# A change to a kernel

A Trainium2 kernel in Tile for eight cores. Each change is traced through the code before it is run; then its result is given, and at the end why.

## The inputs

From the reference program:

~~~python
D_MODEL = 1024
BATCH = 1
SEQ = 256
DEPTH = 2
CTX_LEN = 256
GRID_W = 64
N_MIXERS = 4
ALPHA = (2 * DEPTH) ** 0.25
BETA = (8 * DEPTH) ** -0.25
LN_EPS = 1e-5
ATT_HEADS = 8
ATT_HEAD_DIM = D_MODEL // (2 * ATT_HEADS)
ROPE_THETA = 10000.0
Q_BLOCK = 128
POOL_WINDOWS = (2, 4, 8, 16)
POOL_GROUP = D_MODEL // len(POOL_WINDOWS)
FFT_GROUPS = 4
FFT_GROUP = D_MODEL // FFT_GROUPS
HY_BANDS = 16
HY_EMB = 2 * HY_BANDS + 1
HY_FILTER_HIDDEN = 64
HY_TARGET = 1e-2
HY_FAST = 0.3
HY_SLOW = 1.5
N_EXPERTS = 16
N_GROUPS = 4
EXPERTS_PER_GROUP = N_EXPERTS // N_GROUPS
TOP_K = 2
D_EXPERT = 1024
MOE_BLOCK = 256
kernel_name = "hybrid_diffusion_interleaved_moe_trunk"
~~~

The reference program's inputs, by name, type and shape, before any split over the cores:

~~~text
x: bfloat16 [1, 256, 1024]
c: bfloat16 [1, 1024]
ctx: bfloat16 [1, 256, 1024]
c_ctx: bfloat16 [1024]
mod_w: bfloat16 [2, 1024, 6144]
mod_b: bfloat16 [2, 6144]
ln_g: bfloat16 [2, 2, 1024]
ln_b: bfloat16 [2, 2, 1024]
attn_wqkv: bfloat16 [1, 1024, 3072]
attn_wo: bfloat16 [1, 1024, 1024]
attn_lam: bfloat16 [1, 4, 64]
attn_subln: bfloat16 [1, 128]
pool_w: bfloat16 [1, 4, 256, 256]
pool_scale: bfloat16 [1, 1024]
fnet_w: bfloat16 [0, 1024, 1024]
fnet_b: bfloat16 [0, 1024]
hy_win: bfloat16 [0, 1024, 3072]
hy_bin: bfloat16 [0, 3072]
hy_conv_w: bfloat16 [0, 3, 3072]
hy_conv_b: bfloat16 [0, 3072]
hy_f1: bfloat16 [0, 33, 64]
hy_fb1: bfloat16 [0, 64]
hy_f2: bfloat16 [0, 64, 64]
hy_fb2: bfloat16 [0, 64]
hy_f3: bfloat16 [0, 64, 2048]
hy_freq: bfloat16 [0, 64]
hy_skip: bfloat16 [0, 1024]
hy_wo: bfloat16 [0, 1024, 1024]
hy_bo: bfloat16 [0, 1024]
router_w: bfloat16 [1024, 16]
router_b: bfloat16 [16]
moe_wg: bfloat16 [2, 16, 1024, 1024]
moe_wu: bfloat16 [2, 16, 1024, 1024]
moe_wd: bfloat16 [2, 16, 1024, 1024]
~~~

## The kernel

This version passes the check below.

~~~python
import math
import numpy as np
import ml_dtypes
from concourse import mybir
import concourse.bass as bass
S8 = ("core_a", "core_b", "hbm")
GROUPS = [list(range(8))]
BF = mybir.dt.bfloat16
HF = mybir.dt.float16
F32 = mybir.dt.float32
I32 = mybir.dt.int32
ALU = mybir.AluOpType
ACTF = mybir.ActivationFunctionType
AX = mybir.AxisListType
PE_E, ACT_E, DVE_E, SP_E, POOL_E = mybir.EngineType.PE, mybir.EngineType.Activation, mybir.EngineType.DVE, mybir.EngineType.SP, mybir.EngineType.Pool
C = 64
DEPTH = 4
ALPHA = 4 ** 0.25
EPS = 1e-5
LAM_INIT = 0.8 - 0.6 * math.exp(0.0)
def input_shard_spec():
    return {
        "c": (None, S8),
        "c_ctx": (S8,),
        "mod_w": (None, S8, None),
        "attn_wo": (None, S8, None),
        "moe_wg": (None, S8, None, None),
        "moe_wu": (None, S8, None, None),
        "moe_wd": (None, S8, None, None),
    }
def _tables():
    bf = ml_dtypes.bfloat16
    t = np.arange(256)
    half = 32
    inv = 10000.0 ** (-np.arange(0, half, 2, dtype=np.float32) / half)
    ar = (t // 64).astype(np.float32)[:, None] * inv
    ac = (t % 64).astype(np.float32)[:, None] * inv
    ang = np.concatenate([ar, ac], axis=-1).T
    rope = np.concatenate([np.cos(ang), np.sin(ang)], axis=1)
    edge = list(range(8)) + list(range(24, 32))
    own = edge + list(range(8, 24))
    pool = np.zeros((8, 128, 2, 4, 32), np.float32)
    for g, win in enumerate((2, 4, 8, 16)):
        A = np.zeros((256, 256), np.float64)
        for q in range(256):
            lo = min(max(q - win // 2, 0), 256)
            hi = min(max(q - win // 2 + win, 0), 256)
            A[q, lo:hi] += 1.0 / (hi - lo)
        for s in range(8):
            rows = A[32 * s:32 * s + 32]
            for r in range(8):
                if r != s:
                    pool[s, 16 * r:16 * r + 16, 0, g, :] = rows[:, [32 * r + t for t in edge]].T
            pool[s, 0:32, 1, g, :] = rows[:, [32 * s + t for t in own]].T
    return rope.astype(np.float16), pool.reshape(8, 128, 256).astype(np.float16)
def kernel(tc, ins, outs):
    nc = tc.nc
    rope_np, pool_np = _tables()
    rope_d = nc.inline_tensor(rope_np, name="k_rope")
    pool_d = nc.inline_tensor(pool_np, name="k_pool")
    V, A, G, PE, SP = nc.vector, nc.scalar, nc.gpsimd, nc.tensor, nc.sync
    cc_box = []
    nsem = [0]
    def exchange(dst, src, **kw):
        cc = cc_box[0]
        recv = cc.sems[nsem[0]]
        nsem[0] += 1
        cc.remote_dma_broadcast_einops(dst, src, remote_sem=recv, **kw)
        cc.wait_inc(recv, 16, acquire=[dst])
    with tc.sbuf_pool(name="sb", bufs=1) as sb, tc.sbuf_pool(name="wp", bufs=29) as wp, tc.psum_pool(name="pp", bufs=8) as pp:
        ea_cm = tc.sbuf_pool(name="ea", bufs=1)
        ea = ea_cm.__enter__()
        cnt = [0]
        def bank(dt=F32):
            cnt[0] += 1
            return pp.tile([128, 512 if dt == F32 else 1024], dt, tag="b", name=f"bk{cnt[0]}")
        def T(shape, dt, name):
            return sb.tile(shape, dt, name=name)
        mAall = T([128, 8, 32], F32, "mAall")
        mBall = T([128, 8, 32], F32, "mBall")
        mCall = T([128, 8, 48], F32, "mCall")
        arecv = [T([128, 8, 64], HF, f"arecv{h}") for h in range(4)]
        has = [T([128, 2, 1024], HF, f"ha{q}") for q in range(2)]
        wrs = [T([128, 2, 2], F32, f"wr{l}") for l in range(2)]
        oall = has[1][:].bitcast(BF).rearrange("p i (r f) -> p (i r) f", f=256)
        shared = [mAall, mBall, mCall, *arecv, has[0], has[1], wrs[0], wrs[1]]
        cc_cm = tc.collective(replica_groups=GROUPS, shared_outs=[t[:] for t in shared], sems=24)
        cc_box.append(cc_cm.__enter__())
        cT = T([128, 2], BF, "cT")
        A.dma_start(out=cT[:, 0:1], in_=ins["c"].rearrange("o p -> p o"))
        bulk = []
        def bulk_dma(out, in_, eng=SP):
            d = eng.dma_start(out=out, in_=in_)
            if len(bulk) >= DEPTH:
                tc.add_manual_dep(d.ins, bulk[-DEPTH].ins.name, mybir.DependencyInfo(mybir.DependencyClass.Sync, mybir.DependencyReason.DATA), reason="bounded DMA queue")
            bulk.append(d)
        def load_mod(l, q):
            w = wp.tile([128, 2048], BF, tag="w", name=f"mw{l}{q}")
            for h in range(2):
                bulk_dma(w[:, 1024 * h:1024 * h + 1024], ins["mod_w"][l][:, 2048 * q + 1024 * h:2048 * q + 1024 * h + 1024], A if l + q < h else SP)
                if l + q + h == 0:
                    SP.dma_start(out=cT[:, 1:2], in_=ins["c_ctx"].rearrange("(p o) -> p o", o=1))
            return w
        def order(inst, prev):
            tc.add_manual_dep(inst.ins, prev.ins.name, mybir.DependencyInfo(mybir.DependencyClass.NoSync, mybir.DependencyReason.SCHED_ONLY), reason="queue order")
            return inst
        def act_set(name, after):
            order(A.preload_act_table_set(name), after)
        mslice = lambda l, j: modw[l][j // 16][:, 128 * (j % 16):128 * (j % 16) + 128]
        ident_t = T([128, 128], BF, "ident")
        ident = ident_t[:]
        modw = [[load_mod(0, 0)], []]
        wo = T([128, 1024], BF, "wo")
        G.dma_start(out=wo[:, 0:512], in_=ins["attn_wo"][0][:, 0:512])
        ones = T([128, 128], BF, "ones")
        G.memset(ones[:], 1.0)
        G.affine_select(out=ident, in_=ones[:], pattern=[[1, 128]], compare_op=ALU.is_equal, fill=0.0, base=0, channel_multiplier=-1)
        xr = wp.tile([128, 2, 1024], BF, tag="w", name="xr")
        cr = wp.tile([128, 2, 1024], BF, tag="w", name="cr")
        mbrow = ea.tile([96, 128], BF, name="mbrow")
        SP.dma_start(out=mbrow[:], in_=ins["mod_b"].rearrange("l (s d) -> (l s) d", d=128))
        SP.dma_start(out=xr[:], in_=ins["x"][0].rearrange("(i p) d -> p i d", p=128))
        lamb = ea.tile([1, 256], BF, name="lamb")
        SP.dma_start(out=lamb[:], in_=ins["attn_lam"].rearrange("o a b -> o (a b)"))
        rope32 = ea.tile([32, 512], HF, name="rope32")
        SP.dma_start(out=rope32[:], in_=rope_d[:, :])
        rows = ea.tile([73, 128], BF, name="rows")
        SP.dma_start(out=rows[0:32], in_=ins["ln_g"].rearrange("l j (k d) -> (l j k) d", d=128))
        SP.dma_start(out=rows[32:64], in_=ins["ln_b"].rearrange("l j (k d) -> (l j k) d", d=128))
        SP.dma_start(out=wo[:, 512:1024], in_=ins["attn_wo"][0][:, 512:1024])
        A.preload_act_table_set("exp_and_others")
        th = T([128, 2], F32, "th")
        ld = A.activation(out=th[:], in_=cT[:], func=ACTF.Tanh, scale=0.5)
        act_set("natural_log_exp_and_others", ld)
        s32 = T([128, 2], F32, "s32")
        V.scalar_tensor_tensor(out=s32[:], in0=th[:], scalar=1.0, in1=cT[:], op0=ALU.add, op1=ALU.mult)
        sc = T([128, 2, 2], HF, "sc")
        V.tensor_copy(sc[:, :, 0], s32[:])
        V.tensor_sub(sc[:, :, 1], s32[:], sc[:, :, 0])
        b = bank()
        for j in range(16):
            PE.matmul(b[:, 4 * j:4 * j + 4], mslice(0, j), sc[:].rearrange("p v h -> p (v h)"), start=True, stop=True)
        mA = T([128, 32], F32, "mA")
        mAi = V.tensor_reduce(out=mA[:], in_=b[:, 0:64].rearrange("p (s h) -> p s h", h=2), axis=AX.X, op=ALU.add)
        exchange(mAall[:], mA[:], repeat="R p f -> S p R f")
        d = SP.dma_start(out=cr[:], in_=ins["ctx"][0].rearrange("(i p) d -> p i d", p=128))
        tc.add_manual_dep(d.ins, mAi.ins.name, mybir.DependencyInfo(mybir.DependencyClass.Sync, mybir.DependencyReason.DATA), reason="the modulation exchange goes first")
        pid = nc.sync.partition_id()
        wqkv = ea.tile([128, 8, 3, 128], BF, name="wqkv")
        for s in range(3):
            SP.dma_start(
                out=wqkv[:, :, s, :],
                in_=ins["attn_wqkv"][0][:, bass.ds(pid * 128 + s * 1024, 128)].rearrange("(k p) f -> p k f", p=128),
            )
        modw[0] += [load_mod(0, 1)]
        modw[0] += [load_mod(0, 2)]
        SP.dma_start(out=rows[64:72], in_=ins["pool_scale"].rearrange("o (k d) -> (o k) d", d=128))
        SP.dma_start(out=rows[72:73], in_=ins["attn_subln"][:, :])
        rbb = T([1, 16], BF, "rbb")
        poolA = T([128, 2, 4, 32], HF, "poolA")
        gbrow = T([128, 2, 256], BF, "gbrow")
        small = [
            lambda: SP.dma_start(out=rbb[:], in_=ins["router_b"].rearrange("(o e) -> o e", o=1)),
            lambda: SP.dma_start(out=poolA[:].rearrange("p a b c -> p (a b c)"), in_=pool_d[bass.ds(pid, 1)].rearrange("o p f -> (o p) f")),
        ]
        gb4 = T([4, 2, 256], BF, "gb4")
        for a, nm in ((0, "ln_g"), (1, "ln_b")):
            small.append(lambda a=a, nm=nm: SP.dma_start(out=gb4[:, a], in_=ins[nm][1, 1].rearrange("(q f) -> q f", f=256)))
        def load_experts(l):
            res = [[], []]
            def piece(e, m, q):
                w = wp.tile([128, 2, 1024], BF, tag="w", name=f"w{l}{e}{m}{q}")
                src = ins[m][l, e].rearrange("(k p) f -> p k f", p=128)
                for h in range(2):
                    bulk_dma(w[:, h, :], src[:, 2 * q + h, :])
                if small:
                    small.pop(0)()
                return w
            for e in range(2):
                for m in ("moe_wg", "moe_wu"):
                    res[e].append([piece(e, m, q) for q in range(4)])
            res[0].append([])
            res[1].append([])
            for q in range(4):
                ws_ = [wp.tile([128, 8, 256], BF, tag="w", name=f"w{l}{e}d{q}") for e in range(2)]
                for h in range(2):
                    for e in range(2):
                        src = ins["moe_wd"][l, e].rearrange("(k p) f -> p k f", p=128)
                        bulk_dma(ws_[e][:, 4 * h:4 * h + 4, :], src[:, 4 * h:4 * h + 4, 256 * q:256 * q + 256])
                for e in range(2):
                    res[e][2].append(ws_[e])
            return res
        W0 = load_experts(0)
        kc = T([128, 384], BF, "kc")
        permT = kc[:, 0:128]
        tri = kc[:, 128:256]
        iota = kc[:, 256:384]
        i4 = ident.rearrange("p (b h c) -> p b h c", b=4, h=2)
        p4 = permT.rearrange("p (b h c) -> p b h c", b=4, h=2)
        G.tensor_scalar(out=p4[:, :, 0], in0=i4[:, :, 1], scalar1=-1.0, scalar2=None, op0=ALU.mult)
        G.tensor_copy(p4[:, :, 1], i4[:, :, 0])
        G.affine_select(out=tri, in_=ones[:], pattern=[[1, 128]], compare_op=ALU.is_gt, fill=0.0, base=0, channel_multiplier=-1)
        G.iota(iota, pattern=[[1, 128]], base=0, channel_multiplier=0, allow_small_or_imprecise_dtypes=True)
        sel = T([4, 128], BF, "sel")
        G.affine_select(out=sel[:], in_=ones[0:4], pattern=[[1, 128]], compare_op=ALU.is_ge, fill=0.0, base=0, channel_multiplier=-32)
        G.affine_select(out=sel[:], in_=sel[:], pattern=[[-1, 128]], compare_op=ALU.is_ge, fill=0.0, base=31, channel_multiplier=32)
        unfold = ea.tile([32, 128], BF, name="unfold")
        for d in range(2):
            G.tensor_copy(unfold[:].rearrange("u (a r d c) -> u a r d c", a=2, r=2, d=2)[:, :, :, d, :], ident[0:32, 0:32].rearrange("u (r c) -> u r c", r=2).unsqueeze(1).to_broadcast([32, 2, 2, 16]))
        ones1w = ea.tile([1, 128], F32, name="ones1w")
        G.memset(ones1w[:], 1.0)
        lp = ea.tile([1, 2, 64], F32, name="lp")
        lv = lamb[:].rearrange("p (a b d) -> p a b d", a=2, b=2)
        G.tensor_mul(lp[:], lv[:, :, 0, :], lv[:, :, 1, :])
        pidg = nc.gpsimd.partition_id()
        rope = T([128, 512], HF, "rope")
        cosT = rope[:, 0:256]
        sinT = rope[:, 256:512]
        onesD = T([128, 128], BF, "onesD")
        G.memset(onesD[:], 1.0 / 1024)
        epsb = T([128, 1], F32, "epsb")
        G.memset(epsb[:], EPS)
        ones128 = T([128, 128], BF, "ones128")
        G.memset(ones128[:], 1.0 / 128)
        ones1 = T([1, 32], F32, "ones1")
        G.memset(ones1[:], 1.0)
        modbT = T([128, 96], F32, "modbT")
        b = bank(BF)
        PE.transpose(b[:, 0:96], mbrow[:], ident[0:96, 0:96])
        V.tensor_copy(modbT[:], b[:, 0:96])
        seg12 = modbT[:].rearrange("p (a s k) -> p a s k", a=4, s=3)[:, :, 1:3, :]
        G.tensor_scalar(out=seg12, in0=seg12, scalar1=1.0, scalar2=None, op0=ALU.add)
        modb = lambda l: modbT[:, l * 48:l * 48 + 48]
        constT = T([128, 73], F32, "constT")
        lng = lambda l, j: constT[:, (l * 2 + j) * 8:(l * 2 + j) * 8 + 8]
        lnb = lambda l, j: constT[:, 32 + (l * 2 + j) * 8:32 + (l * 2 + j) * 8 + 8]
        psc = constT[:, 64:72]
        xT = ea.tile([128, 8, 512], BF, name="xT")
        for s, src in ((0, xr), (1, cr)):
            for k4 in range(2):
                b = bank(BF)
                for kk in range(4):
                    k = 4 * k4 + kk
                    for i in range(2):
                        PE.transpose(b[:, kk * 256 + i * 128:kk * 256 + i * 128 + 128], src[:, i, k * 128:k * 128 + 128], ident)
                (V.tensor_copy if k4 == 0 else A.copy)(xT[:, 4 * k4:4 * k4 + 4, 256 * s:256 * s + 256], b[:].rearrange("p (a f) -> p a f", a=4))
            if s == 0:
                b = bank()
                PE.matmul(b[:], unfold[:], rope32[:], start=True, stop=True)
                A.copy(rope[:], b[:])
                xa = T([128, 256], F32, "xa0")
                G.tensor_scalar(out=xa[:].rearrange("p (k t) -> p k t", k=8), in0=xT[:, :, bass.ds(pidg * 32, 32)], scalar1=ALPHA, scalar2=None, op0=ALU.mult)
                ls = T([1, 2], F32, "ls")
                V.tensor_reduce(out=ls[:], in_=lp[:], axis=AX.X, op=ALU.add)
        mAs = T([128, 2, 16], F32, "mAs")
        V.tensor_reduce(out=mAs[:].rearrange("p v s -> p s v"), in_=mAall[:].rearrange("p r (s v) -> p s v r", v=2), axis=AX.X, op=ALU.add)
        mod1 = T([128, 2, 16], F32, "mod1")
        V.scalar_tensor_tensor(out=mod1[:], in0=mAs[:], scalar=0.5, in1=modb(0)[:, 0:16].unsqueeze(1).to_broadcast([128, 2, 16]), op0=ALU.mult, op1=ALU.add)
        hT = ea.tile([128, 8, 512], HF, name="hT")
        for k in range(8):
            V.tensor_scalar(out=hT[:, k, 0:256], in0=xT[:, k, 0:256], scalar1=mod1[:, 0, 8 + k:9 + k], scalar2=mod1[:, 0, k:k + 1], op0=ALU.mult, op1=ALU.add)
            if k % 2 == 0:
                A.activation(out=hT[:, k, 256:512], in_=xT[:, k, 256:512], func=ACTF.Identity, scale=mod1[:, 1, 8 + k:9 + k], bias=mod1[:, 1, k:k + 1])
            else:
                V.tensor_scalar(out=hT[:, k, 256:512], in0=xT[:, k, 256:512], scalar1=mod1[:, 1, 8 + k:9 + k], scalar2=mod1[:, 1, k:k + 1], op0=ALU.mult, op1=ALU.add)
        rw8 = ea.tile([8, 128, 16], BF, name="rw8", tag="xT")
        G.dma_start(out=rw8[:].rearrange("k p e -> k (p e)"), in_=ins["router_w"].rearrange("(k p) e -> k (p e)", p=128))
        bq = bank()
        bk = bank()
        for k in range(8):
            PE.matmul(bq[:, 0:256], wqkv[:, k, 0, :], hT[:, k, 0:256], start=(k == 0), stop=(k == 7))
            PE.matmul(bk[:], wqkv[:, k, 1, :], hT[:, k, :], start=(k == 0), stop=(k == 7))
        qk = ea.tile([128, 512], HF, name="qk")
        A.copy(qk[:, 0:256], bq[:, 0:256])
        A.copy(qk[:, 256:512], bk[:, 0:256])
        kr = ea.tile([128, 512], HF, name="kr")
        qr = ea.tile([128, 256], HF, name="qr")
        br = bank()
        br2 = bank()
        PE.matmul(br[:, 0:256], permT, qk[:, 0:256], start=True, stop=True)
        PE.matmul(br2[:, 0:256], permT, qk[:, 256:512], start=True, stop=True)
        t1 = ea.tile([128, 2, 256], F32, name="t1")
        t2 = ea.tile([128, 2, 256], F32, name="t2")
        V.tensor_mul(t1[:, 0], bq[:, 0:256], cosT)
        V.tensor_mul(t2[:, 0], br[:, 0:256], sinT)
        V.tensor_add(qr[:], t1[:, 0], t2[:, 0])
        V.tensor_mul(t1[:, 1], bk[:, 0:256], cosT)
        A.copy(kr[:, 256:512], bk[:, 256:512])
        V.tensor_mul(t2[:, 1], br2[:, 0:256], sinT)
        V.tensor_add(kr[:, 0:256], t1[:, 1], t2[:, 1])
        bv = bank()
        for kt in range(4):
            for k in range(8):
                PE.matmul(bv[:, 128 * kt:128 * kt + 128], hT[:, k, 128 * kt:128 * kt + 128], wqkv[:, k, 2, :], start=(k == 0), stop=(k == 7))
        b = bank()
        PE.matmul(b[:, 0:2], ones1w[:], ls[:], start=True, stop=True)
        le = T([128, 2], F32, "le")
        A.activation(out=le[:], in_=b[:, 0:2], func=ACTF.Exp)
        nlam = T([128, 1], F32, "nlam")
        G.tensor_sub(nlam[:], le[:, 1:2], le[:, 0:1])
        G.tensor_scalar(out=nlam[:], in0=nlam[:], scalar1=-LAM_INIT, scalar2=None, op0=ALU.add)
        pr = ea.tile([128, 2, 2, 512], HF, name="pr")
        dg = ea.tile([128, 2, 2, 128], HF, name="dg")
        st = ea.tile([128, 4, 4], F32, name="st")
        for i in range(2):
            for n in range(2):
                u = 2 * i + n
                bs = bank()
                PE.matmul(bs[:], qr[64 * n:64 * n + 64, 128 * i:128 * i + 128], kr[64 * n:64 * n + 64, :], start=True, stop=True)
                V.reduce_max(out=st[:, u, 0:1], in_=bs[:], axis=AX.X)
                V.tensor_scalar(out=st[:, u, 1:2], in0=st[:, u, 0:1], scalar1=-0.125, scalar2=None, op0=ALU.mult)
                A.activation(out=pr[:, i, n], in_=bs[:], func=ACTF.Exp, scale=0.125, bias=st[:, u, 1:2], accum_out=st[:, u, 2:3])
                V.reciprocal(st[:, u, 3:4], st[:, u, 2:3])
                if n == 1:
                    V.tensor_scalar(out=dg[:, i, n], in0=ident, scalar1=st[:, u, 3:4], scalar2=nlam[:], op0=ALU.mult, op1=ALU.mult)
                else:
                    V.tensor_scalar(out=dg[:, i, n], in0=ident, scalar1=st[:, u, 3:4], scalar2=None, op0=ALU.mult)
        vs = ea.tile([128, 512], HF, name="vs")
        A.copy(vs[:], bv[:])
        mB = T([128, 32], F32, "mB")
        b = bank()
        for j in range(32):
            PE.matmul(b[:, 2 * j:2 * j + 2], mslice(0, 16 + j), sc[:, 0], start=True, stop=True)
        V.tensor_reduce(out=mB[:], in_=b[:, 0:64].rearrange("p (s h) -> p s h", h=2), axis=AX.X, op=ALU.add)
        exchange(mBall[:], mB[:], repeat="R p f -> S p R f")
        b = bank(BF)
        PE.transpose(b[:, 0:73], rows[:], ident[0:73, 0:73])
        V.tensor_copy(constT[:], b[:, 0:73])
        rwf = T([128, 8, 16], F32, "rwf")
        b = bank(BF)
        for e in range(16):
            PE.transpose(b[:, 8 * e:8 * e + 8], rw8[:, :, e], ident[0:8, 0:8])
        V.tensor_copy(rwf[:].rearrange("p k e -> p e k"), b[:, 0:128].rearrange("p (e k) -> p e k", k=8))
        aT = ea.tile([128, 4, 256], HF, name="aT")
        osq = ea.tile([128, 256], BF, name="osq")
        oT = T([128, 256], HF, "oT")
        subln = T([128, 1], F32, "subln")
        G.tensor_scalar(out=subln[:], in0=constT[:, 72:73], scalar1=1.0 - LAM_INIT, scalar2=None, op0=ALU.mult)
        for i in range(2):
            b = bank()
            for kt in range(4):
                for n in range(2):
                    PE.matmul(b[:, kt * 128:kt * 128 + 128], pr[:, i, n, 128 * kt:128 * kt + 128], dg[:, i, n], start=(n == 0), stop=(n == 1))
            (V.tensor_copy if i == 0 else A.copy)(aT[:, :, 128 * i:128 * i + 128], b[:].rearrange("p (a f) -> p a f", a=4))
        bo = bank()
        for i in range(2):
            for kt in range(4):
                PE.matmul(bo[:, 128 * i:128 * i + 128], vs[:, 128 * kt:128 * kt + 128], aT[:, kt, 128 * i:128 * i + 128], start=(kt == 0), stop=(kt == 3))
        A.activation(out=osq[:], in_=bo[:, 0:256], func=ACTF.Square)
        b = bank()
        PE.matmul(b[:, 0:256], ones128[:], osq[:], start=True, stop=True)
        M0 = T([128, 48], F32, "M0")
        V.tensor_reduce(out=M0[:, 16:48], in_=mBall[:].rearrange("p r f -> p f r"), axis=AX.X, op=ALU.add)
        M0i = V.scalar_tensor_tensor(out=M0[:, 16:48], in0=M0[:, 16:48], scalar=0.5, in1=modb(0)[:, 16:48], op0=ALU.mult, op1=ALU.add)
        lo_ = ea.tile([128, 256], F32, name="lo_")
        A.activation(out=lo_[:], in_=b[:, 0:256], func=ACTF.Ln, bias=epsb[:])
        ro_ = ea.tile([128, 256], F32, name="ro_")
        A.activation(out=ro_[:], in_=lo_[:], func=ACTF.Exp, scale=-0.5)
        order(V.scalar_tensor_tensor(out=oT[:], in0=bo[:, 0:256], scalar=subln[:], in1=ro_[:], op0=ALU.mult, op1=ALU.mult), M0i)
        ea_cm.__exit__(None, None, None)
        la_cm = tc.tile_pool(name="la", bufs=1, reuse_waits="tile")
        la = la_cm.__enter__()
        identH = T([128, 128], HF, "identH")
        G.tensor_copy(identH[:], ident)
        rbf = T([1, 16], F32, "rbf")
        G.tensor_copy(rbf[:], rbb[:])
        yxs = [la.tile([128, 8, 256], HF, name=f"yx{l}", tag=f"yx{l}") for l in range(2)]
        for y in yxs:
            G.memset(y[:], 0.0)
        abuf = [T([128, 8, 2, 32], HF, f"abuf{h}") for h in range(4)]
        def bc(v, n=8):
            return v.unsqueeze(2).to_broadcast([128, n, 32])
        def r8(ap):
            return ap.rearrange("p (k t) -> p k t", t=32)
        def send_quarter(q, bb, gate, yx=None, behind=None):
            ab = abuf[q]
            k = 2 * q
            if yx is None:
                V.tensor_scalar(out=ab[:, :, 0, :], in0=bb[0][:, 0:256].rearrange("p (s t) -> p s t", s=8), scalar1=gate[:, k:k + 1], scalar2=None, op0=ALU.mult)
            else:
                V.scalar_tensor_tensor(out=ab[:, :, 0, :], in0=bb[0][:, 0:256].rearrange("p (s t) -> p s t", s=8), scalar=gate[:, k:k + 1], in1=yx[:, k, :].rearrange("p (s t) -> p s t", s=8), op0=ALU.mult, op1=ALU.add)
            A.activation(out=ab[:, :, 1, :], in_=bb[1][:, 0:256].rearrange("p (s t) -> p s t", s=8), func=ACTF.Copy, scale=gate[:, k + 1:k + 2])
            if behind is not None:
                one = G.tensor_copy(ab[0:1, 0, 0, 0:1], ab[0:1, 0, 0, 0:1])
                tc.add_manual_dep(one.ins, behind.ins.name, mybir.DependencyInfo(mybir.DependencyClass.Sync, mybir.DependencyReason.DATA), reason="the last weights go first")
            exchange(arecv[q][:], ab[:].rearrange("p s k t -> p s (k t)"), rearrange="R p S f -> S p R f")
        def warm(n, after):
            b = bank()
            for i in range(n):
                mm = PE.matmul(b[:], ident, rope[:], start=True, stop=True)
                order(mm, after)
                after = mm
            return after
        last_sum, last_comb = [None], [None]
        def high_low(x, name):
            o = sb.tile([128, 2, 256], HF, name=name + "hl", tag="hl")
            G.tensor_copy(o[:, 0], x)
            G.tensor_sub(o[:, 1], x, o[:, 0])
            return o
        def sum_quarter(q, xhl):
            b = bank()
            for r in range(-2, 8):
                mm = PE.matmul(b[:, 0:64], ident, xhl[:, r + 2, 64 * q:64 * q + 64] if r < 0 else arecv[q][:, r, :], start=(r == -2), stop=(r == 7))
                if r == -2:
                    order(mm, last_comb[0] if q == 0 else last_sum[0])
                last_sum[0] = mm
            return b[:, 0:64]
        lncnt = [0]
        def squares(us):
            ub = sb.tile([128, 4, 2, 64], BF, name=f"ub{lncnt[0]}", tag="ub")
            for q in range(4):
                V.tensor_copy(ub[:, q, 0], us[q])
                A.activation(out=ub[:, q, 1], in_=us[q], func=ACTF.Square)
            return ub
        def rstd_of(vv, st, first=False):
            n = vv.shape[-1]
            V.tensor_copy(vv[:, 0], st[:, 0:n])
            V.tensor_mul(vv[:, 1], vv[:, 0], vv[:, 0])
            var = V.tensor_sub(vv[:, 2], st[:, n:2 * n], vv[:, 1])
            if first:
                var = V.tensor_scalar(out=vv[:, 2], in0=vv[:, 2], scalar1=0.0, scalar2=None, op0=ALU.max)
                A.activation(out=vv[:, 2], in_=vv[:, 2], func=ACTF.Ln, bias=epsb[:])
                A.activation(out=vv[:, 3], in_=vv[:, 2], func=ACTF.Exp, scale=-0.5)
            else:
                A.activation(out=vv[:, 3], in_=vv[:, 2], func=ACTF.Abs_reciprocal_sqrt, bias=epsb[:])
            return var
        def layer_norm(us):
            n = lncnt[0]
            ub = squares(us)
            lncnt[0] += 1
            b = bank()
            for k in range(8):
                mm = PE.matmul(b[:, 0:64].rearrange("p (a t) -> p a t", a=2), onesD[:], ub[:, k // 2, :, 32 * (k % 2):32 * (k % 2) + 32], start=(k == 0), stop=(k == 7))
                if k == 0:
                    order(mm, last_sum[0])
            vv = sb.tile([128, 4, 32], F32, name=f"vv{n}", tag="vv")
            var = rstd_of(vv[:], b[:, 0:64], n == 0)
            xc = sb.tile([128, 256], F32, name=f"xc{n}", tag="xc")
            xn = sb.tile([128, 256], F32, name=f"xn{n}", tag="xn")
            for q in range(4):
                order(V.tensor_sub(r8(xc[:, 64 * q:64 * q + 64]), r8(us[q]), vv[:, 0].unsqueeze(1).to_broadcast([128, 2, 32])), var)
            V.tensor_mul(r8(xn[:]), r8(xc[:]), vv[:, 3].unsqueeze(1).to_broadcast([128, 8, 32]))
            return xn
        def residual(xn, l, j, name):
            ga = T([128, 2, 8], F32, name + "g")
            G.tensor_scalar(out=ga[:, 0], in0=lng(l, j), scalar1=ALPHA, scalar2=None, op0=ALU.mult)
            G.tensor_scalar(out=ga[:, 1], in0=lnb(l, j), scalar1=ALPHA, scalar2=None, op0=ALU.mult)
            t = sb.tile([128, 256], F32, name=name + "_t", tag="aff_t")
            G.tensor_mul(r8(t[:]), r8(xn[:]), bc(ga[:, 0]))
            o = sb.tile([128, 256], F32, name=name, tag="xa", bufs=2)
            G.tensor_add(r8(o[:]), r8(t[:]), bc(ga[:, 1]))
            return o
        def rows_allgather(xn, ab_, name, ha):
            xb = sb.tile([128, 256], HF, name=name + "_xb", tag="xb")
            if ab_ is None:
                xv, bv_ = r8(xn[:]), r8(xb[:])
                V.tensor_copy(bv_[:, :, 0:16].rearrange("p k (a t) -> p k a t", a=2), xv.rearrange("p k (a t) -> p k a t", a=4)[:, :, 0::3, :])
                A.copy(bv_[:, :, 16:32], xv[:, :, 8:24])
            else:
                t = sb.tile([128, 256], F32, name=name + "_xt", tag="xt")
                V.tensor_mul(r8(t[:]), r8(xn[:]), bc(ab_[:, 0]))
                xbi = V.tensor_add(r8(xb[:]), r8(t[:]), bc(ab_[:, 1]))
            hr = la.tile([32, 1024], HF, name=name + "_hr", tag="hr")
            for h in range(2):
                b = bank(HF)
                for k in range(4 * h, 4 * h + 4):
                    tr = PE.transpose(b[0:32, 128 * k - 512 * h:128 * k - 512 * h + 128], xb[:, 32 * k:32 * k + 32], identH[:])
                last = (V.tensor_copy if ab_ is None and h == 0 else A.copy)(hr[:, 512 * h:512 * h + 512], b[0:32, 0:512])
            if ab_ is None:
                exchange(ha[:, 0, :], hr[0:16], repeat="R t f -> S (R t) f")
            else:
                exchange(ha[:], hr[:], repeat="R (i t) f -> S (R t) i f", sizes={"t": 16})
            return hr, last, None if ab_ is None else xbi, tr
        def coef(l, j, M, seg_sh, seg_sc, nm):
            ab_ = T([128, 2, 8], F32, nm)
            s = M[:, 8 * seg_sc:8 * seg_sc + 8]
            G.tensor_mul(ab_[:, 0], lng(l, j), s)
            G.tensor_mul(ab_[:, 1], lnb(l, j), s)
            G.tensor_add(ab_[:, 1], ab_[:, 1], M[:, 8 * seg_sh:8 * seg_sh + 8])
            return ab_
        def router_coef(ab_, nm):
            rwa = T([128, 8, 16], F32, nm + "rwa")
            G.tensor_mul(rwa[:], rwf[:], ab_[:, 0].unsqueeze(2).to_broadcast([128, 8, 16]))
            bb = T([128, 8, 32], F32, nm + "bb")
            G.tensor_copy(bb[:], bc(ab_[:, 1]))
            return rwa, bb
        def moe(l, xn, ab_, rc, W, gate, xa_in):
            nm = f"m{l}"
            rt = lambda shape, dt, name: la.tile(shape, dt, name=nm + name, tag="mo_" + name)
            ha = has[0]
            yx = yxs[l]
            rwa, bb = rc
            b = bank()
            for k in range(8):
                mm = PE.matmul(b[0:32, 0:16], bb[:, k, :], rwf[:, k, :], start=(k == 0), stop=False)
                if k == 0:
                    order(mm, last_sum[0])
            PE.matmul(b[0:32, 0:16], ones1[:], rbf[:], start=False, stop=False)
            for k in range(8):
                PE.matmul(b[0:32, 0:16], xn[:, 32 * k:32 * k + 32], rwa[:, k, :], start=False, stop=(k == 7))
            hr, hrc, xbi, tr = rows_allgather(xn, ab_, nm, ha)
            wm = warm(12, tr)
            act_set("exp_and_others", hrc)
            mx = rt([32, 1], F32, "mx")
            order(V.reduce_max(out=mx[:], in_=b[0:32, 0:16], axis=AX.X, negate=True), xbi)
            ee = rt([32, 4, 4], F32, "ee")
            ex = A.activation(out=ee[:].rearrange("p a b -> p (a b)"), in_=b[0:32, 0:16], func=ACTF.Exp, bias=mx[:])
            pm = rt([32, 4, 2], F32, "pm")
            cd = rt([32, 4, 3], F32, "cd")
            V.tensor_tensor(out=pm[:], in0=ee[:, :, 0::2], in1=ee[:, :, 1::2], op=ALU.max)
            V.tensor_add(cd[:, :, 1:3], ee[:, :, 0::2], ee[:, :, 1::2])
            V.tensor_add(cd[:, :, 0:1], pm[:, :, 0:1], pm[:, :, 1:2])
            gs = rt([32, 4], F32, "gs")
            V.tensor_reduce(out=gs[:], in_=cd[:], axis=AX.X, op=ALU.max)
            gm = rt([32, 1], F32, "gm")
            V.reduce_max(out=gm[:], in_=gs[:], axis=AX.X)
            em = rt([32, 16], F32, "em")
            V.scalar_tensor_tensor(out=em[:].rearrange("p (a b) -> p a b", a=4), in0=gs[:].unsqueeze(2).to_broadcast([32, 4, 4]), scalar=gm[:], in1=ee[:], op0=ALU.is_ge, op1=ALU.mult)
            t8 = rt([32, 8], F32, "t8")
            V.max(out=t8[:], in_=em[:])
            gr = rt([32, 1], F32, "gr")
            V.reciprocal(gr[:], gm[:])
            er = rt([32, 16], F32, "er")
            V.tensor_scalar(out=er[:], in0=em[:], scalar1=gr[:], scalar2=None, op0=ALU.mult)
            wt = rt([32, 16], F32, "wt")
            V.scalar_tensor_tensor(out=wt[:], in0=em[:], scalar=t8[:, 1:2], in1=er[:], op0=ALU.is_ge, op1=ALU.mult)
            wr = wrs[l]
            exchange(wr[:], wt[:], rearrange="R (i t) (S e) -> S (R t) i e", sizes={"t": 16})
            mk = rt([128, 2, 2], BF, "mk")
            V.tensor_scalar(out=mk[:], in0=wr[:], scalar1=0.0, scalar2=None, op0=ALU.is_gt)
            off = rt([128, 2, 2], F32, "off")
            V.tensor_scalar(out=off[:], in0=wr[:], scalar1=0.0, scalar2=-1000.0, op0=ALU.is_le, op1=ALU.mult)
            wrb = rt([128, 2, 2, 2], HF, "wrb")
            G.tensor_copy(wrb[:, :, 0], wr[:])
            G.tensor_sub(wrb[:, :, 1], wr[:], wrb[:, :, 0])
            bp = bank()
            order(PE.matmul(bp[:, 0:2], tri, mk[:, 0], start=True, stop=True), wm)
            PE.matmul(bp[:, 2:4], ones[:], mk[:, 0], start=True, stop=False)
            PE.matmul(bp[:, 2:4], tri, mk[:, 1], start=False, stop=True)
            for i in range(2):
                PE.matmul(bp[:, 4:6], ones[:], mk[:, i], start=(i == 0), stop=(i == 1))
            pos = rt([128, 4], F32, "pos")
            V.tensor_add(pos[:], bp[:, 0:4], off[:].rearrange("p a b -> p (a b)"))
            oh = rt([128, 2, 2, C], BF, "oh")
            for i in range(2):
                for e in range(2):
                    ohi = V.tensor_scalar(out=oh[:, i, e], in0=iota[:, 0:C], scalar1=pos[:, 2 * i + e:2 * i + e + 1], scalar2=None, op0=ALU.is_equal)
            cntm = rt([128, 1], I32, "cntm")
            order(V.reduce_max(out=cntm[:], in_=bp[:, 4:6], axis=AX.X), ohi)
            ohp = [oh[:, i].rearrange("p e c -> p (e c)") for i in range(2)]
            xe = rt([128, 8, 2 * C], HF, "xe")
            for k4 in range(2):
                b = bank()
                for kk in range(4):
                    k = 4 * k4 + kk
                    for i in range(2):
                        PE.matmul(b[:, kk * 128:kk * 128 + 128], ha[:, i, 128 * k:128 * k + 128], ohp[i], start=(i == 0), stop=(i == 1))
                (V.tensor_copy if k4 == 0 else A.copy)(xe[:, 4 * k4:4 * k4 + 4, :], b[:].rearrange("p (a f) -> p a f", a=4))
            cnt_r = nc.values_load(cntm[0:1, 0:1], engines=(PE_E, ACT_E, DVE_E, SP_E, POOL_E), min_val=0, max_val=256)
            with tc.If(cnt_r > C):
                posx = rt([128, 4], F32, "posx")
                V.tensor_scalar(out=posx[:], in0=pos[:], scalar1=float(-C), scalar2=None, op0=ALU.add)
                wrx = rt([128, 2, 2, 2], HF, "wrx")
                V.tensor_copy(wrx[:], wrb[:])
                with tc.For_i(0, ((cnt_r + (127 - C)) >> 7) * 2) as pv:
                    ev = pv & 1
                    def weights(m, h, name):
                        ws_ = []
                        for kh in range(2):
                            w = la.tile([128, 4, 512], BF, name=f"{nm}x{name}{kh}", tag="mo_xw", bufs=2)
                            G.dma_start(out=w[:], in_=ins[m][l, bass.ds(ev, 1)].rearrange("o (k p) f -> p (o k) f", p=128)[:, 4 * kh:4 * kh + 4, 512 * h:512 * h + 512])
                            ws_.append(w)
                        return ws_
                    ox = rt([128, 2, 128], HF, "ox")
                    for i in range(2):
                        V.tensor_scalar(out=ox[:, i], in0=iota[:, 0:128], scalar1=posx[:, 2 * i:2 * i + 1], scalar2=None, op0=ALU.is_equal)
                    xx = rt([128, 8, 128], HF, "xx")
                    for k4 in range(2):
                        b = bank()
                        for kk in range(4):
                            k = 4 * k4 + kk
                            for i in range(2):
                                PE.matmul(b[:, 128 * kk:128 * kk + 128], ha[:, i, 128 * k:128 * k + 128], ox[:, i], start=(i == 0), stop=(i == 1))
                        V.tensor_copy(xx[:, 4 * k4:4 * k4 + 4, :], b[:].rearrange("p (a f) -> p a f", a=4))
                    oxT = rt([128, 8, 2, 16], BF, "oxT")
                    b = bank(HF)
                    for i in range(2):
                        PE.transpose(b[:, 128 * i:128 * i + 128], ox[:, i], identH[:])
                    V.tensor_copy(oxT[:].rearrange("p r i t -> p i r t"), b[:, 0:256].rearrange("p (i r t) -> p i r t", i=2, r=8))
                    wx2 = rt([128, 2], F32, "wx2")
                    wx = rt([128, 1], F32, "wx")
                    b = bank()
                    for i in range(2):
                        PE.matmul(b[:, 0:2], ox[:, i], wrx[:, i, :, 0], start=(i == 0), stop=(i == 1))
                    V.tensor_scalar(out=wx2[:], in0=b[:, 0:2], scalar1=0.5, scalar2=None, op0=ALU.mult)
                    V.tensor_add(wx[:], wx2[:, 0:1], wx2[:, 1:2])
                    hx = rt([128, 1024], HF, "hxx")
                    for h in range(2):
                        gu = []
                        for m in ("moe_wg", "moe_wu"):
                            w = weights(m, h, f"{m}{h}")
                            b = bank()
                            for k in range(8):
                                PE.matmul(b[:], xx[:, k], w[k // 4][:, k % 4, :], start=(k == 0), stop=(k == 7))
                            gu.append(b)
                        tx = rt([128, 512], F32, "tx")
                        A.activation(out=tx[:], in_=gu[0][:], func=ACTF.Tanh, scale=0.5)
                        V.scalar_tensor_tensor(out=tx[:], in0=tx[:], scalar=1.0, in1=gu[0][:], op0=ALU.add, op1=ALU.mult)
                        V.tensor_mul(hx[:, 512 * h:512 * h + 512], tx[:], gu[1][:])
                    hxT = rt([128, 8, 128], HF, "hxT")
                    b = bank(HF)
                    for j in range(8):
                        PE.transpose(b[:, 128 * j:128 * j + 128], hx[:, 128 * j:128 * j + 128], identH[:])
                    V.tensor_copy(hxT[:].rearrange("p j t -> p (j t)"), b[:, 0:1024])
                    yxe = rt([128, 512], HF, "yxe")
                    for h in range(2):
                        w = weights("moe_wd", h, f"wd{h}")
                        by = bank()
                        for j in range(8):
                            PE.matmul(by[:], hxT[:, j], w[j // 4][:, j % 4, :], start=(j == 0), stop=(j == 7))
                        V.tensor_scalar(out=yxe[:], in0=by[:], scalar1=wx[:], scalar2=None, op0=ALU.mult)
                        for kk in range(4):
                            k = 4 * h + kk
                            b = bank()
                            PE.matmul(b[:, 0:256], yxe[:, 128 * kk:128 * kk + 128], oxT[:].rearrange("p r i t -> p (r i t)"), start=True, stop=True)
                            V.scalar_tensor_tensor(out=yx[:, k, :], in0=b[:, 0:256], scalar=(gate[:, k:k + 1] if k % 2 == 0 else 1.0), in1=yx[:, k, :], op0=ALU.mult, op1=ALU.add)
                    px = rt([128, 2, 1], F32, "px")
                    V.tensor_scalar(out=px[:], in0=posx[:, 0::2].unsqueeze(2), scalar1=-128.0, scalar2=None, op0=ALU.add)
                    V.tensor_copy(posx[:, 0::2], posx[:, 1::2])
                    V.tensor_copy(posx[:, 1::2].unsqueeze(2), px[:])
                    wrt = rt([128, 2, 2], HF, "wrt")
                    V.tensor_copy(wrt[:], wrx[:, :, :, 0])
                    V.tensor_copy(wrx[:, :, :, 0], wrx[:, :, :, 1])
                    V.tensor_copy(wrx[:, :, :, 1], wrt[:])
            hxs = []
            for e in range(2):
                wg, wu, wd = W[e]
                hx = la.tile([128, 8, C], HF, name=f"{nm}hx{e}", tag="mo_hx", bufs=2)
                for jh in range(2):
                    bg = bank()
                    bu = bank()
                    for w, bx in ((wg, bg), (wu, bu)):
                        for j in range(4):
                            fj = (jh * 4 + j) * 128
                            for k in range(8):
                                PE.matmul(bx[:, C * j:C * j + C], w[k // 2][:, k % 2, fj:fj + 128], xe[:, k, e * C:e * C + C], start=(k == 0), stop=(k == 7))
                    tt = la.tile([128, 4 * C], F32, name=f"{nm}tt{e}{jh}", tag="mo_tt", bufs=2)
                    last = A.activation(out=tt[:], in_=bg[:, 0:4 * C], func=ACTF.Tanh, scale=0.5)
                    V.scalar_tensor_tensor(out=tt[:], in0=tt[:], scalar=1.0, in1=bg[:, 0:4 * C], op0=ALU.add, op1=ALU.mult)
                    V.tensor_mul(hx[:, 4 * jh:4 * jh + 4, :].rearrange("p a c -> p (a c)"), tt[:], bu[:, 0:4 * C])
                hxs.append(hx)
            act_set("abs_reciprocal_sqrt_and_small", last)
            if l == 0:
                b = bank()
                PE.matmul(b[:], sel[:], gb4[:].rearrange("p a f -> p (a f)"), start=True, stop=True)
                V.tensor_copy(gbrow[:].rearrange("p a f -> p (a f)"), b[:])
            bw = bank()
            for i in range(2):
                PE.matmul(bw[:, 0:4], ohp[i], wrb[:, i].rearrange("p a e -> p (a e)"), start=(i == 0), stop=(i == 1))
            wsb = rt([128, 4], F32, "wsb")
            V.tensor_copy(wsb[:], bw[:, 0:4])
            ws = rt([128, 1], F32, "ws")
            for e in range(2):
                q = slice(C * e, C * e + C)
                G.tensor_add(ws[q], wsb[q, e:e + 1], wsb[q, 2 + e:3 + e])
            G.tensor_scalar(out=ws[:], in0=ws[:], scalar1=0.5, scalar2=None, op0=ALU.mult)
            bt = bank(BF)
            for i in range(2):
                PE.transpose(bt[:, 128 * i:128 * i + 128], ohp[i], ident)
            ohT = rt([128, 8, 2, 16], BF, "ohT")
            V.tensor_copy(ohT[:].rearrange("p r i t -> p i r t"), bt[:, 0:256].rearrange("p (i r t) -> p i r t", i=2, r=8))
            ye = rt([128, 1024], HF, "ye")
            bys = {}
            def down(q):
                nb = 2 if q == 3 else 1
                by = [bank() for _ in range(nb)]
                n = 256 // nb
                for j in range(8):
                    for i in range(nb):
                        for e in range(2):
                            PE.matmul(by[i][C * e:C * e + C, 0:n], hxs[e][:, j, :], W[e][2][q][:, j, n * i:n * i + n], start=(j == 0), stop=(j == 7))
                if q == 3:
                    V.tensor_scalar(out=ye[:, 768:896], in0=by[0][:, 0:128], scalar1=ws[:], scalar2=None, op0=ALU.mult)
                    A.activation(out=ye[:, 896:1024], in_=by[1][:, 0:128], func=ACTF.Copy, scale=ws[:])
                elif q % 2 == 0:
                    V.tensor_scalar(out=ye[:, 256 * q:256 * q + 256], in0=by[0][:, 0:256], scalar1=ws[:], scalar2=None, op0=ALU.mult)
                else:
                    A.activation(out=ye[:, 256 * q:256 * q + 256], in_=by[0][:, 0:256], func=ACTF.Copy, scale=ws[:])
            def combine(q):
                bb = [bank(), bank()]
                PE.matmul(bb[1][:, 0:256], identH[:], yx[:, 2 * q + 1, :], start=True, stop=False)
                for kk in range(2):
                    k = 2 * q + kk
                    last_comb[0] = PE.matmul(bb[kk][:, 0:256], ye[:, 128 * k:128 * k + 128], ohT[:].rearrange("p r i t -> p (r i t)"), start=(kk == 0), stop=True)
                send_quarter(q, bb, gate, yx, bulk[-3] if l == 1 and q == 0 else None)
            xhl = high_low(xa_in[:], nm)
            for step in (down, 0), (down, 1), (combine, 0), (down, 2), (combine, 1), (combine, 2), (down, 3), (combine, 3):
                step[0](step[1])
            return [sum_quarter(q, xhl) for q in range(4)]
        ab01 = coef(0, 0, M0, 3, 4, "c01")
        rc01 = router_coef(ab01, "c01")
        us = []
        xhl = high_low(xa[:], "at")
        for q in range(4):
            bb = [bank(), bank()]
            for kk in range(2):
                k = 2 * q + kk
                last_comb[0] = PE.matmul(bb[kk][:, 0:256], wo[:, 128 * k:128 * k + 128], oT[:], start=True, stop=True)
            send_quarter(q, bb, M0[:, 16:24])
        us = [sum_quarter(q, xhl) for q in range(4)]
        xn = layer_norm(us)
        modw[1] = [load_mod(1, q) for q in range(3)]
        poolw = wp.tile([128, 4, 2, 256], BF, tag="w", name="poolw")
        for h in range(2):
            bulk_dma(poolw[:, 2 * h:2 * h + 2], ins["pool_w"][0, 2 * h:2 * h + 2].rearrange("g (h p) e -> p g h e", p=128))
        xa = residual(xn, 0, 0, "xa1")
        us = moe(0, xn, ab01, rc01, W0, M0[:, 40:48], xa)
        W1 = load_experts(1)
        b = bank()
        for j in range(48):
            PE.matmul(b[:, 2 * j:2 * j + 2], mslice(1, j), sc[:, 0], start=True, stop=True)
        mC = T([128, 48], F32, "mC")
        V.tensor_reduce(out=mC[:], in_=b[:, 0:96].rearrange("p (s h) -> p s h", h=2), axis=AX.X, op=ALU.add)
        exchange(mCall[:], mC[:], repeat="R p f -> S p R f")
        M1 = T([128, 48], F32, "M1")
        V.tensor_reduce(out=M1[:], in_=mCall[:].rearrange("p r f -> p f r"), axis=AX.X, op=ALU.add)
        V.scalar_tensor_tensor(out=M1[:], in0=M1[:], scalar=0.5, in1=modb(1), op0=ALU.mult, op1=ALU.add)
        ab02 = coef(0, 1, M1, 0, 1, "c02")
        ab11 = coef(1, 0, M1, 3, 4, "c11")
        rc11 = router_coef(ab11, "c11")
        g11p = T([128, 8], F32, "g11p")
        G.tensor_mul(g11p[:], M1[:, 16:24], psc)
        xn = layer_norm(us)
        ha = has[1]
        hr = rows_allgather(xn, None, "pl", ha)[0]
        xa = residual(xn, 0, 1, "xa2")
        b = bank()
        for k in range(8):
            PE.matmul(b[:, 32 * k:32 * k + 32], hr[:, 128 * k:128 * k + 128], poolA[0:32, 1, k // 2, :], start=True, stop=True)
        pT = T([128, 8, 32], HF, "pT")
        pd = sb.tile([128, 256], F32, name="pd", tag="xt2")
        V.tensor_sub(pd[:], b[:, 0:256], xn[:])
        b = bank()
        for k in range(8):
            PE.matmul(b[:, 32 * k:32 * k + 32], ha[:, 0, 128 * k:128 * k + 128], poolA[:, 0, k // 2, :], start=True, stop=True)
        V.tensor_add(pd[:], b[:, 0:256], pd[:])
        V.tensor_mul(pT[:], r8(pd[:]), bc(ab02[:, 0]))
        u11 = T([128, 256], F32, "u11")
        us = []
        for h in range(2):
            by = bank()
            for g in range(2 * h, 2 * h + 2):
                for eh in range(2):
                    c0 = 32 * (2 * (g - 2 * h) + eh)
                    for dh in range(2):
                        PE.matmul(by[:, c0:c0 + 32], poolw[:, g, dh, 128 * eh:128 * eh + 128], pT[:, 2 * g + dh, :], start=(dh == 0), stop=(dh == 1))
            uh = u11[:, 128 * h:128 * h + 128]
            V.tensor_mul(r8(uh), r8(by[:, 0:128]), bc(g11p[:, 4 * h:4 * h + 4], 4))
            V.tensor_add(uh, uh, xa[:, 128 * h:128 * h + 128])
            us += [uh[:, 0:64], uh[:, 64:128]]
        xn = layer_norm(us)
        xa = residual(xn, 1, 0, "xa3")
        us = moe(1, xn, ab11, rc11, W1, M1[:, 40:48], xa)
        ub = squares(us)
        b = bank(BF)
        bs = bank()
        for q in range(4):
            for kk in range(2):
                order(PE.transpose(b[32 * q:32 * q + 32, 128 * kk:128 * kk + 128], ub[:, q, 0, 32 * kk:32 * kk + 32], ident, tile_position=(0, 32 * q)), last_sum[0])
        for a in range(2):
            for k in range(8):
                for c4 in range(4):
                    PE.matmul(bs[32 * c4:32 * c4 + 32, a:a + 1], ub[:, k // 2, a, 32 * (k % 2):32 * (k % 2) + 32], onesD[:, 0:1], start=(k == 0), stop=(k == 7), tile_position=(0, 32 * c4))
        bg = T([128, 256], F32, "bg")
        V.tensor_mul(bg[:], b[:, 0:256], gbrow[:, 0])
        vv = T([128, 3], F32, "vvo")
        V.tensor_scalar(out=vv[:, 0:1], in0=bs[:, 0:1], scalar1=-1.0, scalar2=None, op0=ALU.mult)
        var = V.scalar_tensor_tensor(out=vv[:, 1:2], in0=vv[:, 0:1], scalar=bs[:, 0:1], in1=bs[:, 1:2], op0=ALU.mult, op1=ALU.add)
        A.activation(out=vv[:, 2:3], in_=vv[:, 1:2], func=ACTF.Abs_reciprocal_sqrt, bias=epsb[:])
        order(V.scalar_tensor_tensor(out=bg[:], in0=gbrow[:, 0], scalar=vv[:, 0:1], in1=bg[:], op0=ALU.mult, op1=ALU.add), var)
        orow = T([128, 256], BF, "orow")
        V.scalar_tensor_tensor(out=orow[:], in0=bg[:], scalar=vv[:, 2:3], in1=gbrow[:, 1], op0=ALU.mult, op1=ALU.add)
        for h in range(2):
            exchange(oall[64 * h:64 * h + 64], orow[64 * h:64 * h + 64], repeat="R p f -> S p R f")
        for c4 in range(4):
            (SP if c4 % 2 == 0 else A).dma_start(
                out=outs[0][0].rearrange("(r t) f -> t r f", t=32)[:, :, 256 * c4:256 * c4 + 256],
                in_=oall[32 * c4:32 * c4 + 32])
        cc_cm.__exit__(None, None, None)
        la_cm.__exit__(None, None, None)
~~~

## The check

Each version is built for the chip and then run in the instruction-level simulator with its race detector on. The run must end, and the outputs must be finite and agree with the reference within bounds. A version can fail by a data race, a semaphore race, a deadlock, NaN or inf, wrong values, a read of memory that it has not written, or a refusal by the build. The simulator fills memory that was never written with NaN and refuses most reads of bytes that still belong to an earlier tile. Tile gives a tile its slot at its first write; tiles of one tag take their slots in the order in which the code first writes them, while other ready work may be reordered; a deadlock over slots is found when the kernel is built.

## Change 1, to the kernel above

~~~diff
--- before.py
+++ after.py
@@ -218,6 +218,9 @@
         sinT = rope[:, 256:512]
         onesD = T([128, 128], BF, "onesD")
         G.memset(onesD[:], 1.0 / 1024)
+        mnp = T([128, 2], BF, "mnp")
+        G.memset(mnp[:, 0:1], -1.0 / 1024)
+        G.memset(mnp[:, 1:2], 1.0 / 1024)
         epsb = T([128, 1], F32, "epsb")
         G.memset(epsb[:], EPS)
         ones128 = T([128, 128], BF, "ones128")
@@ -730,6 +733,9 @@
         rc11 = router_coef(ab11, "c11")
         g11p = T([128, 8], F32, "g11p")
         G.tensor_mul(g11p[:], M1[:, 16:24], psc)
+        diag_g = T([128, 8, 128], BF, "diag_g")
+        for k in range(8):
+            G.tensor_scalar(out=diag_g[:, k], in0=ident, scalar1=lng(1, 1)[:, k:k + 1], scalar2=None, op0=ALU.mult)
         xn = layer_norm(us)
         ha = has[1]
         hr = rows_allgather(xn, None, "pl", ha)[0]
@@ -762,26 +768,26 @@
         xa = residual(xn, 1, 0, "xa3")
         us = moe(1, xn, ab11, rc11, W1, M1[:, 40:48], xa)
         ub = squares(us)
-        b = bank(BF)
+        b = bank()
         bs = bank()
         for q in range(4):
             for kk in range(2):
-                order(PE.transpose(b[32 * q:32 * q + 32, 128 * kk:128 * kk + 128], ub[:, q, 0, 32 * kk:32 * kk + 32], ident, tile_position=(0, 32 * q)), last_sum[0])
-        for a in range(2):
-            for k in range(8):
+                order(PE.matmul(b[32 * q:32 * q + 32, 128 * kk:128 * kk + 128], ub[:, q, 0, 32 * kk:32 * kk + 32], diag_g[:, 2 * q + kk, :], start=True, stop=True, tile_position=(0, 32 * q)), last_sum[0])
+            for k in (2 * q, 2 * q + 1):
                 for c4 in range(4):
-                    PE.matmul(bs[32 * c4:32 * c4 + 32, a:a + 1], ub[:, k // 2, a, 32 * (k % 2):32 * (k % 2) + 32], onesD[:, 0:1], start=(k == 0), stop=(k == 7), tile_position=(0, 32 * c4))
+                    PE.matmul(bs[32 * c4:32 * c4 + 32, 0:2], ub[:, q, 0, 32 * (k % 2):32 * (k % 2) + 32], mnp[:], start=(k == 0), stop=(k == 7), tile_position=(0, 32 * c4))
+            for k in (2 * q, 2 * q + 1):
+                for c4 in range(4):
+                    PE.matmul(bs[32 * c4:32 * c4 + 32, 2:3], ub[:, q, 1, 32 * (k % 2):32 * (k % 2) + 32], mnp[:, 1:2], start=(k == 0), stop=(k == 7), tile_position=(0, 32 * c4))
         bg = T([128, 256], F32, "bg")
-        V.tensor_mul(bg[:], b[:, 0:256], gbrow[:, 0])
         vv = T([128, 3], F32, "vvo")
-        V.tensor_scalar(out=vv[:, 0:1], in0=bs[:, 0:1], scalar1=-1.0, scalar2=None, op0=ALU.mult)
-        var = V.scalar_tensor_tensor(out=vv[:, 1:2], in0=vv[:, 0:1], scalar=bs[:, 0:1], in1=bs[:, 1:2], op0=ALU.mult, op1=ALU.add)
+        var = V.scalar_tensor_tensor(out=vv[:, 1:2], in0=bs[:, 0:1], scalar=bs[:, 1:2], in1=bs[:, 2:3], op0=ALU.mult, op1=ALU.add)
         A.activation(out=vv[:, 2:3], in_=vv[:, 1:2], func=ACTF.Abs_reciprocal_sqrt, bias=epsb[:])
-        order(V.scalar_tensor_tensor(out=bg[:], in0=gbrow[:, 0], scalar=vv[:, 0:1], in1=bg[:], op0=ALU.mult, op1=ALU.add), var)
+        order(V.scalar_tensor_tensor(out=bg[:], in0=gbrow[:, 0], scalar=bs[:, 0:1], in1=b[:, 0:256], op0=ALU.mult, op1=ALU.add), var)
         orow = T([128, 256], BF, "orow")
         V.scalar_tensor_tensor(out=orow[:], in0=bg[:], scalar=vv[:, 2:3], in1=gbrow[:, 1], op0=ALU.mult, op1=ALU.add)
-        for h in range(2):
-            exchange(oall[64 * h:64 * h + 64], orow[64 * h:64 * h + 64], repeat="R p f -> S p R f")
+        for h in range(4):
+            exchange(oall[32 * h:32 * h + 32], orow[32 * h:32 * h + 32], repeat="R p f -> S p R f")
         for c4 in range(4):
             (SP if c4 % 2 == 0 else A).dma_start(
                 out=outs[0][0].rearrange("(r t) f -> t r f", t=32)[:, :, 256 * c4:256 * c4 + 256],
~~~

### Trace

1. The diff, in order.
   - `mnp` [128,2] BF: G memsets of -1/1024 and 1/1024, one column each.
   - `diag_g` [128,8,128] BF: eight G writes of `ident` scaled by `lng(1, 1)`, 2048 bytes per partition.
   - `b` becomes an F32 bank. The eight transposes become matmuls with `diag_g[:, 2 * q + kk, :]`.
   - The statistics loop moves inside `q`. Columns 0:2 of `bs` take the means, column 2 takes the mean square.
   - The product with `gbrow[:, 0]` and the negated copy into `vv[:, 0:1]` go. The variance and `bg` instructions read PSUM directly.
   - The output exchange goes from two pieces of 64 partitions to four of 32.

2. Who writes the new names? `mnp` has both columns written before the tail. `constT` is filled by `V.tensor_copy(constT[:], b[:, 0:73])` long before `diag_g`. `lng(1, 1)` is columns 24:32, so column k is the gain of feature block k on feature partitions, which matches contraction row p of `ub` block k=2q+kk. Gains originate as BF, and the diagonal holds a gain times 1, so BF loses nothing. Both G operations stay in SBUF. This place closes.

3. Does the matmul replace the transpose correctly? For q=0, kk=0, the stationary operand is [128,32] and the moving operand is a [128,128] diagonal. The output is partitions 0:32, columns 0:128, holding u times g. For q=3, kk=1, it is partitions 96:128, columns 128:256, block 7. Each group is `start=True, stop=True`, and columns 0:128 keep their data when the second start clears bits, because starts clear bits rather than data. 256 fp32 values fit one bank. The product with g is therefore already in `b`, and dropping `V.tensor_mul` is consistent.

4. Are there enough semaphores for four output pieces? Calls of `exchange`: mA 1, mB 1, attention quarters 4, first MoE 2+4, mC 1, pool 1, second MoE 2+4. That is 20. Four output calls use indices 20 to 23, and `sems=24` supplies exactly those. Each has its own receive semaphore and wait. The slices 0:32, 32:64, 64:96 and 96:128 cover `oall`, and each final DMA reads exactly one of them.

5. Do the groups in `bs` survive interleaving? Take c4=0, quadrant 0.
   - q=0: k=0 on columns 0:2 has start true, and k=1 adds. Columns 0:2 hold blocks 0 and 1.
   - Still q=0: `PE.matmul(bs[32 * c4:32 * c4 + 32, 2:3], ..., start=(k == 0), ...)` has start true at k=0. The Trainium skill's PSUM page says that a first matmul clears the written bits of the whole 2 KiB bank in each quadrant it writes. The bits of columns 0:2 are now clear, their data still there.
   - q=1: k=2 on columns 0:2 has start false and finds clear bits. It overwrites, and blocks 0 and 1 are lost. k=3 adds.
   - q=1, column 2: its own bit is set since k=0, so k=2 and k=3 add.
   - q=3: k=6 and k=7 add everywhere.
   Final state: columns 0:2 cover blocks 2 to 7, that is 768 of 1024 features; column 2 covers all eight. The other three quadrants repeat this. The former loop finished all of a=0 before a=1 opened, so its clearing did no harm. No instruction between them restores the lost sum.

6. How large is that error? `vv` and `bg` use minus the sum over blocks 2 to 7, divided by 1024. A row whose full mean is near zero generally has a nonzero mean over six of its eight blocks. The error shifts each row by g times that difference and disturbs the variance. Its size depends on the data, so on its own it could be modest.

7. Are the operands of the new variance instruction legal? `in0=bs[:, 0:1], scalar=bs[:, 1:2], in1=bs[:, 2:3]`. The scalar is a pointer operand. The two tensors `in0` and `in1` both lie in PSUM. The PSUM page allows a VectorE instruction one PSUM tensor input and says that with two, the second reads as zeros with no error; pointer scalars do not count. The old line had `vv[:, 0:1]` in SBUF as in0. With zeros for the mean square, the variance becomes minus the squared partial mean, and `Abs_reciprocal_sqrt` of that plus 1e-5 is grossly wrong. A builder could also refuse such an operand pair; the page only describes silence.
   The `bg` instruction has `gbrow` in SBUF, `b` as its only PSUM tensor and `bs[:, 0:1]` as scalar, so it stays within that rule.

8. Space: per partition, with tiles padded to 32 bytes, `wp` is 29 × 4096 = 118784. The tiles of `sb` come to about 49150 before the change, and `ea` to 43328. That is about 211260 against 208 KiB = 212992. The change adds 2048 + 32, giving about 213340, a few hundred bytes over if all of `sb` is reserved beside `ea`. `diag_g` is first written after `ea` has closed, and `la` in its place is smaller, roughly 39 KB. If slots are found at first write, it fits. The printed lines do not decide which accounting the builder uses, so this remains a possible refusal.

9. Ordering: the variance and `bg` reads depend on `bs` and `b` in separate banks, tracked by Tile, and the order edge from `var` is on one queue. PE writes to a bank finish in issue order. Different c4 values are column tiles on disjoint quadrants, so no row-tile collision arises.

10. Forecast: two value faults occur on every schedule. The written bits of `bs` are cleared mid-group, dropping a quarter of the features from the mean, and the variance takes two tensors from PSUM. Both leave finite numbers. A build refusal over space or the PSUM operand pair is the rival. Wrong values is the likeliest first failure.

Verdict before the run: it gives wrong values (chance of passing: 7 in 100).

### Result

The version was refused by the build.

~~~text
ValueError: Not enough space for pool "ea" with 42.3125 kb per partition, max_allocated=0 in MemoryType.SB. There was 41.8125 kb per partition left
Pool allocated at kernel.py:82
~~~

## Trying a fix

Step 8 found it: `diag_g` (2048 bytes) and `mnp` (32) join `sb`, leaving 41.8125 of the 42.3125 kb `ea` needs. Without `diag_g`, 43.8125 are left. It belongs in `la`, which follows `ea`. Steps 5 and 7 need a separate `bm` bank and an SBUF operand.

~~~diff
--- before.py
+++ after.py
@@ -734,5 +734,5 @@
         g11p = T([128, 8], F32, "g11p")
         G.tensor_mul(g11p[:], M1[:, 16:24], psc)
-        diag_g = T([128, 8, 128], BF, "diag_g")
+        diag_g = la.tile([128, 8, 128], BF, name="diag_g", tag="diag_g")
         for k in range(8):
             G.tensor_scalar(out=diag_g[:, k], in0=ident, scalar1=lng(1, 1)[:, k:k + 1], scalar2=None, op0=ALU.mult)
@@ -771,4 +771,5 @@
         b = bank()
         bs = bank()
+        bm = bank()
         for q in range(4):
             for kk in range(2):
@@ -779,8 +780,9 @@
             for k in (2 * q, 2 * q + 1):
                 for c4 in range(4):
-                    PE.matmul(bs[32 * c4:32 * c4 + 32, 2:3], ub[:, q, 1, 32 * (k % 2):32 * (k % 2) + 32], mnp[:, 1:2], start=(k == 0), stop=(k == 7), tile_position=(0, 32 * c4))
+                    PE.matmul(bm[32 * c4:32 * c4 + 32, 0:1], ub[:, q, 1, 32 * (k % 2):32 * (k % 2) + 32], mnp[:, 1:2], start=(k == 0), stop=(k == 7), tile_position=(0, 32 * c4))
         bg = T([128, 256], F32, "bg")
         vv = T([128, 3], F32, "vvo")
-        var = V.scalar_tensor_tensor(out=vv[:, 1:2], in0=bs[:, 0:1], scalar=bs[:, 1:2], in1=bs[:, 2:3], op0=ALU.mult, op1=ALU.add)
+        V.tensor_copy(vv[:, 0:1], bs[:, 0:1])
+        var = V.scalar_tensor_tensor(out=vv[:, 1:2], in0=vv[:, 0:1], scalar=bs[:, 1:2], in1=bm[:, 0:1], op0=ALU.mult, op1=ALU.add)
         A.activation(out=vv[:, 2:3], in_=vv[:, 1:2], func=ACTF.Abs_reciprocal_sqrt, bias=epsb[:])
         order(V.scalar_tensor_tensor(out=bg[:], in0=gbrow[:, 0], scalar=bs[:, 0:1], in1=b[:, 0:256], op0=ALU.mult, op1=ALU.add), var)
~~~

`ea` now fits with 1.5 kb over, and `la`, about 39 KB before, takes 2 KB more of some 44.8 KB. Each quadrant of `bs` and `bm` carries one accumulation group. The variance has one PSUM tensor. Three tail banks beside the four of `us` make seven of eight. The semaphore count stays 24. Remaining risks are an `la` total larger than estimated and the four smaller output exchanges, neither of which looks likely to fail. Chance of passing: 86 in 100.

The patched version passed the check.

The patched version passed; it was not run on a chip. The patch cures the fault for the check: `diag_g` is no longer reserved beside `ea`. It gives up one direct PSUM read, since the mean is again copied into `vv[:, 0:1]`, and spends one more bank, `bm`. All hunks ran together, so the pass does not prove the `bm` bank or the copy necessary. "Step 8 found it" says too much: that step left the refusal "possible".

## Why change 1 failed

A pool reserves its full size for as long as it is open, whenever its tiles are first written. The rule comes from the message, which sizes a whole pool against what is left, and from the code, where `sb` opens before `ea` and outlives it. Before the change the 1568 bytes spare beside `ea` protected these lines; the two new tiles take 2080.

On a chip. The build refuses this version, so no program exists and nothing reaches a chip.

The trace in hindsight. Step 8 reached the right place and had `ea` right at 43328, but left the matter open: "The printed lines do not decide which accounting the builder uses". It weighed the first-write rule, which governs a tile's slot inside a pool, as if it might set the pool's size. Its `sb` sum, "about 49150", is sound: the printed tiles of `sb`, each padded to 32 bytes, add up to 49152 before the change. With `wp`, `ea` and a limit of exactly 208 KiB that makes the change 352 bytes over, while the message gives 512. The 160 bytes between the two belong to no printed pool, and the Trainium skill's SBUF page gives 208 KiB only as an approximate figure.

Step 10 then ranked wrong values, which need a finished build, above a refusal that precedes any run.

Steps 5 and 7 (written bits of `bs` cleared mid-group; two PSUM tensors in one VectorE instruction) follow the Trainium skill's PSUM page. No run showed either fault, since the build stopped first. The patched version has neither.

To carry over. When a change adds a tile to a pool, add up in bytes all the pools that are open together at the fullest point of that pool's life, however late the new tile is first written.
